# A change to a kernel

A Trainium2 kernel in raw Bass. Each change is traced through the code before it is run; then its result is given, and at the end why.

## The inputs

From the reference program:

~~~python
D_MODEL = 1024
BATCH = 1
SEQ = 512
DEPTH = 2
HEAD_DIM = 64
D_MIX = D_MODEL
DN_HEADS = 6
DN_WIDTH = DN_HEADS * HEAD_DIM
FX_HEADS = 6
FX_WIDTH = FX_HEADS * HEAD_DIM
POOL_GROUPS = 4
POOL_WIDTH = D_MIX - DN_WIDTH - FX_WIDTH
POOL_GROUP_DIM = POOL_WIDTH // POOL_GROUPS
POOL_WINDOWS = (2, 4, 8, 16)
CONV_WIDTH = 4
DN_CHUNK = 64
FX_BLOCK = 128
D_FF = 2816
N_EXPERTS = 8
TOP_K = 2
D_FF_EXPERT = 1536
N_DENSE = (DEPTH + 1) // 2
N_MOE = DEPTH // 2
EPS = 1e-6
N_IN = 4 * DN_WIDTH + 2 * DN_HEADS + 3 * FX_WIDTH + FX_HEADS + POOL_WIDTH
F32 = jnp.float32
DEPTH_2 = 1
CHUNK = 64
N_MEM = 256
A_HEADS = 8
A_HEAD_DIM = 64
A_WIDTH = A_HEADS * A_HEAD_DIM
DECAY_LORA = 64
AAA_LORA = 64
GATE_LORA = 128
LNX_EPS = 64e-5
B_BLOCKS = 8
B_WIDTH = 512
B_BLOCK_DIM = B_WIDTH // B_BLOCKS
B_CONV = 4
LRU_C = 8.0
X_HEADS = 4
X_HEAD_DIM = D_MODEL // X_HEADS
FFN_CONV = 3
NORM_EPS = 1e-6
RWKV_COLS = 3 * A_WIDTH + DECAY_LORA + AAA_LORA + GATE_LORA
_drawn_inputs = setup_inputs
def setup_inputs(seed=0):
    out = dict(first_inputs(seed))
    for name, value in second_inputs(seed + 1).items():
        if name != "x":
            out[name + "_2"] = value
    return out
def setup_inputs(seed=0):
    import zlib
    import numpy as np
    out = dict(_drawn_inputs(seed))
    spreads = {}
    factors = {'fx_qnorm': 3.849,
     'fx_knorm': 3.444,
     'b_in_2': 2.725,
     'k_k_2': 8.0,
     'k_a_2': 3.254,
     'lnx_g_2': 4.09,
     'lnx_b_2': 8.0,
     'conv_b_b_2': 3.892,
     'b_rg_a_2': 8.0,
     'b_rg_x_2': 8.0,
     'norm_x_g_2': 8.0,
     'norm_mem_g_2': 7.849,
     'ffn_conv_b_2': 33.618,
     'norm_ffn_g_2': 8.0}
    for name, (base, spread) in spreads.items():
        noise = np.random.default_rng([zlib.crc32(name.encode()), seed]).standard_normal(out[name].shape)
        drawn = base * np.exp(spread * noise) if base else spread * noise
        out[name] = __import__('jax').numpy.asarray(drawn.astype(out[name].dtype))
    for name, factor in factors.items():
        out[name] = (out[name] * factor).astype(out[name].dtype)
    return out
~~~

## The kernel

This version passes the check below. Parts that the changes do not touch are left out, as marked.

~~~python
import math
from contextlib import ExitStack
import concourse.bass as bass
from concourse import mybir
F32 = mybir.dt.float32
F32R = mybir.dt.float32r
ALU = mybir.AluOpType
ACT = mybir.ActivationFunctionType
AX = mybir.AxisListType
P = 128
T = 512
D = 1024
DT = D // P
TT = T // P
HD = 64
# ... lines 16 to 24 left out
        self.columns = {}
# ... lines 26 to 31 left out
def turn_identity(m, pe, out, n):
    for _ in range(n):
        pe.transpose(out, m.ident[:, :], m.ident[:, :])
# ... lines 35 to 38 left out
    def sb(self, name, shape, dt=F32):
        self.tensors += 1
        return self.enter_context(self.nc.sbuf_tensor(f"{self.what}_{self.tensors}_{name}", shape, dt))
    def banks(self):
        return self.m.all_banks
    def sem(self, name):
        s = self.m.free_sems.pop() if self.m.free_sems else self.nc.alloc_semaphore(f"{name}_{self.what}_{len(self.sems)}")
        self.sems.append(s)
        return s
# ... lines 48 to 55 left out
class Part:
    def __init__(self, sync=None, gpsimd=None, tensor=None, scalar=None, vector=None, start=None, first_tap=None, taps=None,
                 squares=None, sums=None, root=None, scaled=None, steps=None, opened=None):
        self.sync, self.gpsimd, self.tensor, self.scalar, self.vector = sync, gpsimd, tensor, scalar, vector
        self.start, self.first_tap, self.taps, self.squares, self.sums = start, first_tap, taps, squares, sums
        self.root, self.scaled, self.steps, self.opened = root, scaled, steps, opened
# ... lines 62 to 93 left out
    total = sum(len(names) * n for names, _, n, _, _ in params)
    stages = -(-total // P)
    m.early = Early(m, EARLY_AT)
    m.ident = persist.sb("ident", [P, P])
    m.ones = persist.sb("ones", [P, P])
# ... lines 99 to 111 left out
        ps = ph.banks()
        zeroed, filled, const, masked = ph.sem("zeroed"), ph.sem("filled"), ph.sem("const"), ph.sem("masked")
        x_landed = [ph.sem(f"x_landed{t}") for t in range(TT)]
        turned, copied_even, copied_odd = ph.sem("turned"), ph.sem("copied_even"), ph.sem("copied_odd")
        block = ph.enter_context(nc.Block())
        places, at = [], 0
# ... lines 118 to 182 left out
    def __init__(self, m, ph, ps, x, gain, hi, lo, n=T, full=None, rstd=None, keep=None):
# ... lines 184 to 255 left out
        self.tiles, self.hi, self.lo = tiles, hi, lo
# ... lines 257 to 293 left out
        self.rooted, self.scaled, self.rounded, self.done = (ph.sem(f"z_{n}") for n in ("rooted", "scaled", "rounded", "done"))
# ... lines 295 to 297 left out
        act.activation(self.logs, self.logs, ACT.Exp, scale=-0.5).then_inc(self.rooted, 1)
# ... lines 299 to 325 left out
        kt, width, at = sources[0].shape[1], sum(src.shape[2] for src in sources), 0
# ... lines 327 to 336 left out
        self.after, self.tiles_a_group = after, tiles_a_group
# ... lines 338 to 347 left out
        tiles = self.half(q)
# ... lines 349 to 355 left out
    pairs = groups // 2
# ... lines 357 to 376 left out
        ps = ph.banks()
        landed = [[ph.sem(f"landed{s}{q}") for q in range(2)] for s in range(2)]
        first = first and first(ph, ps[:, 7:8])
        rounded, split, full, taken = (ph.sem(s) for s in ("rounded", "split", "full", "taken"))
# ... lines 381 to 392 left out
        at = [[0, 0], [0, 0]]
# ... lines 394 to 401 left out
        def place(j, i, k):
            job = jobs[j]
            slot = (group0[j] + k) % 2
            return slot, i * 2 + (group0[j] + k), [
                i * (16 * job.loads[q]) + (land0[j][slot][q] + 16 * job.loads[q] * (k // 2 + 1)) for q in range(2)]
        def bank(j, k):
            return 4 * ((group0[j] + k) % 2)
# ... lines 409 to 450 left out
        def walk(eng, split_group, empty, before, then, at_first, after_second, extra, opened=None):
# ... lines 452 to 683 left out
    scaled, silu_done, h_done, h_rounded = (ph.sem(n) for n in ("scaled", "silu_done", "h_done", "h_rounded"))
# ... lines 685 to 713 left out
    gate, up, down = m.ins["ffn_gate"][0], m.ins["ffn_up"][0], m.ins["ffn_down"][0]
    half = 11
# ... lines 716 to 725 left out
    m.before = persist.sb("before", [P, CH])
# ... lines 727 to 736 left out
    for base, step, mult in ((0, 1, -HD), (HD - 1, -1, HD)):
# ... lines 738 to 745 left out
    def step(ins):
        nonlocal n
        n += 1
        ins.then_inc(done, 1)
        pool.wait_ge(done, n)
    def keep(view, base, pattern, mult, op=ALU.is_ge, fill=0.0):
        step(pool.affine_select(out=view, in_=view, compare_op=op, fill=fill, base=base, pattern=pattern,
                                channel_multiplier=mult))
# ... lines 754 to 756 left out
        for half in halves:
# ... lines 758 to 760 left out
    for half in halves:
# ... lines 762 to 768 left out
        for half in halves:
# ... lines 770 to 778 left out
    H, pairs = r.heads, r.heads // 2
# ... lines 780 to 784 left out
        ps = ph.banks()
# ... lines 786 to 973 left out
    pairs = r.heads // 2
# ... lines 975 to 978 left out
        ps = ph.banks()
# ... lines 980 to 1098 left out
def turn_part(m, ph, ps, pairs, n=T, banks=8):
    nt = n // P
    tiles = [(src, dst, tile) for src, dst, k in pairs for tile in range(k)]
    turned, kept = ph.sem("turned"), ph.sem("kept")
# ... lines 1103 to 1109 left out
    def vector(dve):
        for k, (_, dst, tile) in enumerate(tiles):
            dve.wait_ge(turned, k + 1)
            dve.tensor_copy(dst[:, :, tile * P:(tile + 1) * P],
                            ps[:, k % banks, 0:n].rearrange("p (t n) -> p t n", t=nt)).then_inc(kept, 1)
    return Part(tensor=tensor, vector=vector)
def turn_phase(m, pairs, n=T):
# ... lines 1117 to 1134 left out
    return Job(groups, nf, load, hi if hi is not None else m.act_hi, lo if lo is not None else m.act_lo, dve, n=more.get("n", T))
def add_job(m, w, ps, nf=2):
# ... lines 1137 to 1156 left out
        ps = ph.banks()
# ... lines 1158 to 1160 left out
        rounded, split, full, taken = (ph.sem(s) for s in ("rounded", "split", "full", "taken"))
# ... lines 1162 to 1167 left out
        N = len(halves)
        bank = lambda g: 4 * (g % 2)
        early_landed = m.early.sent
        landed_by, total = [], [0, 0, 0]
# ... lines 1172 to 1301 left out
    sq_q, sq_k, spare = three(s["a_flat"][:, :]), three(s["z_flat"][:, :]), three(s["bd_flat"][:, :])
# ... lines 1303 to 1308 left out
    row = [ph.sb(f"row{q}", [P, T]) for q in range(2)]
# ... lines 1310 to 1314 left out
    (tap, conv, silu, squared, summed, logged, rooted, normed) = (
        ph.sem(n) for n in ("tap", "conv", "silu", "squared", "summed", "logged", "rooted", "normed"))
    (fsquared, fsummed, flogged, frooted, fnormed) = (
        ph.sem(n) for n in ("fsquared", "fsummed", "flogged", "frooted", "fnormed"))
    g_act, g_dve, rows_done, spread, made, turned, kept = (
        ph.sem(n) for n in ("g_act", "g_dve", "rows_done", "spread", "made", "turned", "kept"))
# ... lines 1321 to 1323 left out
    consts, landed, pooled, p_full, p_kept = (ph.sem(n) for n in ("consts", "landed", "pooled", "p_full", "p_kept"))
# ... lines 1325 to 1377 left out
    def keep(act, n, dst, p, bank=7):
# ... lines 1379 to 1499 left out
    steps = [0]
    def step(dve, ins):
        steps[0] += 1
        ins.then_inc(pooled, 1)
        dve.wait_ge(pooled, steps[0])
    def means(dve, j):
        src, into, other = xp[:, j], spare[:, 0], spare[:, 1]
# ... lines 1507 to 1514 left out
        for rows, total in ((slice(0, HD), into), (slice(HD, P), src)):
# ... lines 1516 to 1594 left out
    def turn(pe, src, p, bank=7):
# ... lines 1596 to 1664 left out
    return Part(sync=sync, gpsimd=gpsimd, scalar=scalar, vector=vector, tensor=tensor, start=start)
def forget_attention_part(m, ph, ps, r, fx, masked):
    H, PIECES = 6, 6 * TT
    q, k, v, v_tok, o_t, q_even, k_even = fx.q, fx.k, fx.v, fx.v_tok, fx.o, fx.q_even, fx.k_even
    prob, prob_t = (m.nc.alloc_sbuf_tensor_at(m.name(n), [P, DT, T], F32, offset=at) for n, at in (("prob", m.hi_at), ("prob_t", m.lo_at)))
    top, total = ph.sb("top", [P, 2, TT]), ph.sb("total", [P, 2, TT])
    v_turned, v_kept, even_copied, even_own, odd_own, odd_keys = (
        ph.sem(s) for s in ("v_turned", "v_kept", "even_copied", "even_own", "odd_own", "odd_keys"))
    scored, causal, topped, exped, inverse, normed, turned, kept, out_full, out_kept = (
        ph.sem(s) for s in ("scored", "causal", "topped", "exped", "inverse", "normed", "turned", "kept", "out_full", "out_kept"))
# ... lines 1675 to 1752 left out
    def scalar(act, n):
        if n == -2:
            copy_even(act, 0)
        if n == -1:
            for p in range(3):
# ... lines 1758 to 1763 stand in the diff
            if h >= 2:
                act.wait_ge(turned, TT * (h - 1))
                act.wait_ge(normed, TT * (h - 1))
            w = (i + 1) * P
            act.activation(prob[:, TT * (h % 2) + i, 0:w], ps[:, 4 + n % 2, 0:w], ACT.Exp, bias=top[:, h % 2, i:i + 1],
                           accum_out=total[:, h % 2, i:i + 1]).then_inc(exped, 1)
# ... lines 1770 to 1778 left out
                copy_even(act, p)
# ... lines 1780 to 1791 stand in the diff
            last = ps[:, 4 + n % 2, i * P:(i + 1) * P]
            dve.tensor_tensor(last, last, m.causal[:, :], ALU.add).then_inc(causal, 1)
            dve.wait_ge(causal, n + 1)
            if n >= 2 * TT:
                dve.wait_ge(exped, n - 2 * TT + 1)
            dve.tensor_reduce(top[:, h % 2, i:i + 1], ps[:, 4 + n % 2, 0:(i + 1) * P], AX.X, ALU.max, negate=True).then_inc(topped, 1)
        if n > LAG + 2 and (n - LAG - 2) % (2 * TT) == 0:
            pair = (n - LAG - 2) // (2 * TT) - 1
            dve.wait_ge(out_full, pair + 1)
            dve.tensor_copy(o_t[:, pair, :], ps[:, 7, :]).then_inc(out_kept, 1)
    part = Part(gpsimd=gpsimd, tensor=tensor, scalar=scalar, vector=vector)
    part.STEPS = PIECES + LAG + 3
    part.exped, part.kept, part.out_kept, part.PIECES, part.PAIRS = exped, kept, out_kept, PIECES, H // 2
    return part
def dn_core_phase(m, layer, r, fx, ready, then):
    nc = m.nc
    pairs, L = 3, 6
    with Phase(m, "core") as ph:
# ... lines 1810 to 1812 left out
        own = lambda p, k: (x, xt)[k][0:HD, p].rearrange("p k t n -> p (k t n)")
        ps = ph.banks()
# ... lines 1815 to 1817 left out
        low, exped = ph.sem("low"), ph.sem("exped")
# ... lines 1819 to 1823 left out
        weighed, squared, summed, logged, rounded, split = (
# ... lines 1825 to 1869 left out
        def _(pe):
# ... lines 1871 to 1963 left out
            for c in range(NCH):
                t, o = c // 2, (c % 2) * CH
                if c == 0:
# ... lines 1967 to 1974 stand in the diff
                if c == NCH - 1:
                    break
                attention.tensor(pe, SCAN + 2 * c)
# ... lines 1978 to 1985 stand in the diff
                attention.tensor(pe, SCAN + 2 * c + 1)
# ... lines 1987 to 2180 left out
            r.last = s.sb("last", [P, 3, NCH])
# ... lines 2182 to 2211 left out
EXPERTS = 8
QUAD = P // 4
SLOTS = P + QUAD
ITEMS = (2 * T + EXPERTS * (SLOTS - 1)) // SLOTS
ITEM_COLS = 16
PICKED = 2 * P
ROUTE_AT = 181_248
class Route:
    EARLY = 6
    GAIN = "norm2_1"
    def __init__(self, m):
# ... lines 2223 to 2225 left out
        self.squared, self.added, self.weighted = (m.nc.alloc_semaphore(f"route_{n}") for n in ("squared", "added", "weighted"))
# ... lines 2227 to 2243 left out
        def vector(dve, j, group):
            if group >= 1:
                dve.wait_ge(job.taken, job.base + group)
                for k in (2 * group - 2, 2 * group - 1):
                    self.weigh(dve, k)
# ... lines 2249 to 2251 left out
        return Part(tensor=lambda pe, j, group, f: None, scalar=scalar, vector=vector, gpsimd=gpsimd)
def route_phase(m, route, x_tok, x_rows, place, lists, table, slots, spare, piece):
    nc = m.nc
    E, N = EXPERTS, ITEM_COLS
    assert ITEMS <= N
    with Phase(m, "route") as ph:
# ... lines 2258 to 2264 stand in the diff
        ints, more_ints = ph.sb("ints", [P, P], mybir.dt.int32), ph.sb("more_ints", [P, 4, QUAD], mybir.dt.int32)
        rows_i, first_i = ph.sb("rows_i", [P, N], mybir.dt.int32), ph.sb("first_i", [P, 1], mybir.dt.int32)
        own_i = ph.sb("own_i", [P, TT, N], mybir.dt.int32)
# ... lines 2268 to 2273 stand in the diff
        mine, shift, before = (ph.sb(n, [P, N]) for n in ("mine", "shift", "before"))
# ... lines 2275 to 2290 stand in the diff
        def _(pool):
            pool.iota(ints[:, :], [[1, P]], base=1, channel_multiplier=0).then_inc(consts, 1)
            pool.iota(more_ints[:, :, :], [[0, 4], [1, QUAD]], base=P + 1, channel_multiplier=0).then_inc(consts, 1)
            pool.iota(rows_i[:, :], [[1, N]], base=0, channel_multiplier=0).then_inc(consts, 1)
            pool.iota(first_i[:, :], [[0, 1]], base=0, channel_multiplier=1).then_inc(consts, 1)
            pool.iota(own_i[:, :, :], [[P, TT], [0, N]], base=0, channel_multiplier=1).then_inc(consts, 1)
# ... lines 2297 to 2305 left out
        def _(sp):
            for t in range(TT):
                sp.wait_ge(kept, 2 * t + 2)
                sp.dma_start(x_rows[t * P:(t + 1) * P, :], x_tok[:, t, :]).then_inc(stored, 16)
            sp.wait_ge(stored, 16 * TT)
        @block.scalar
# ... lines 2312 to 2320 stand in the diff
                    t, half = pieces[n]
                    act.wait_ge(turned, n + 1)
# ... lines 2323 to 2329 stand in the diff
            act.activation(chosen_t[0:E, :], ps[0:E, 7, :], ACT.Copy).then_inc(chosen_kept, 1)
            act.wait_ge(t_full, 3)
            act.wait_ge(filled, 5)
            act.activation(tall[PROB, :], ps[0:E, 1, :], ACT.Copy).then_inc(prob_kept, 1)
# ... lines 2334 to 2338 left out
        def _(pe):
            def turn(n):
# ... lines 2341 to 2343 left out
                for k in range(4):
                    last = pe.transpose(ps[:, 2 + n % RING, k * P:(k + 1) * P], h[:, 4 * half + k, t * P:(t + 1) * P], m.ident[:, :])
                last.then_inc(turned, 1)
            pe.wait_ge(m.early.landed, w_landed)
# ... lines 2348 to 2366 stand in the diff
                    last = pe.transpose(ps[0:E, b, t * P:(t + 1) * P], src[:, t, :], m.ident[:, :])
                last.then_inc(t_full, 1)
            pe.wait_ge(chosen_kept, 1)
            pe.matmul(ps[0:E, 7, :], m.upto[0:E, 0:E], chosen_t[0:E, :], start=True, stop=True).then_inc(nth_full, 1)
            pe.wait_ge(v_done, STEPS["tiles"])
            pe.matmul(ps[0:E, 0, 0:1], m.upto[0:E, 0:E], tiles[0:E, :], start=True, stop=True).then_inc(ended, 1)
# ... lines 2373 to 2378 stand in the diff
                last = pe.matmul(ps[:, 1, t * 3 * N:(t + 1) * 3 * N], tall[0:DEEP, t * P:(t + 1) * P],
                                 wide[0:DEEP, :, :].rearrange("p a n -> p (a n)"), start=True, stop=True)
            last.then_inc(made, 1)
            pe.matmul(ps[0:1, 7, 0:N], expert[0:E, :], wide[0:E, 0, :], start=True, stop=True)
            pe.matmul(ps[0:1, 7, N:N + 1], m.ones[0:E, 0:1], tiles[0:E, :], start=True, stop=True).then_inc(made, 1)
        @block.vector
        def _(dve):
            n = 0
            def step(ins):
                nonlocal n
                n += 1
                ins.then_inc(v_done, 1)
                dve.wait_ge(v_done, n)
            for k in LATE:
# ... lines 2393 to 2427 stand in the diff
            step(dve.tensor_reduce(chosen[:, :, :], above[:, :, :, :], AX.X, ALU.add))
            step(dve.tensor_scalar(chosen[:, :, :], chosen[:, :, :], 2.0, None, ALU.is_lt))
            dve.wait_ge(exped, 1)
            step(dve.tensor_tensor(prob[:, :, :], prob[:, :, :], chosen[:, :, :], ALU.mult))
            step(dve.tensor_reduce(top[:, :], prob[:, :, :], AX.X, ALU.add))
# ... lines 2433 to 2438 stand in the diff
            step(dve.tensor_reduce(tiles[0:E, :], more[0:E, :], AX.X, ALU.add))
# ... lines 2440 to 2445 stand in the diff
            step(dve.tensor_scalar(mine[0:E, :], item[0:E, :], end[0:E, :], None, ALU.is_lt))
            step(dve.tensor_scalar(before[0:E, :], item[0:E, :], begin[0:E, :], None, ALU.is_ge))
# ... lines 2448 to 2460 left out
def experts_phase(m, x_rows, y_rows, place, lists, table, slots, spare, piece, then):
    nc = m.nc
    PAIRS = 3
    A, B = 2 * PAIRS, 4
# ... lines 2465 to 2469 left out
        for half in group:
# ... lines 2471 to 2478 left out
    gate, up = (i_[n].rearrange("o e (k p) f -> p (o e) k f", p=P) for n in ("moe_gate", "moe_up"))
# ... lines 2480 to 2482 left out
    with Phase(m, "experts") as ph:
# ... lines 2484 to 2500 left out
        ps = ph.banks()
# ... lines 2502 to 2520 left out
        def _(sp):
            def load(i, v, e):
                c = v % U
                for q in range(2):
# ... lines 2525 to 2531 left out
                    else:
                        half, part = down_units[c - A]
# ... lines 2534 to 2723 left out
        def _(pe):
# ... lines 2725 to 2731 left out
            def turn_rows(n):
# ... lines 2733 to 2737 left out
                for d in range(DT):
                    last = pe.transpose(ps[:, 3, d * QUAD:(d + 1) * QUAD], xg_o[:, d * P:(d + 1) * P], m.ident[0:QUAD, 0:QUAD])
                last.then_inc(xg_turned, 1)
            pe.nop().then_inc(used, 2)
# ... lines 2742 to 2750 stand in the diff
                    pe.wait_ge(h_done, i * PAIRS + (j + 2))
                    pe.wait_ge(ht_done, i * PAIRS + (j + 1))
# ... lines 2753 to 2757 left out
                def rest_of_slots(v, x, first, begin, end):
                    kt = DT if v < A else 6
                    bank = 4 + (v % 2 if v < A else down_units[v - A][0])
# ... lines 2761 to 2768 left out
                def place_in(v):
                    if v < A:
                        return 0, True, True
                    part = down_units[v - A][1]
                    return 6 * part, part == 0, part == 1
                for v in range(U):
# ... lines 2775 to 2782 left out
                    else:
                        half, part = down_units[v - A]
# ... lines 2785 to 2827 left out
def moe_phase(m, route, then):
    x_rows = m.nc.dram_tensor("x_rows", [T, D], F32).ap()
    y_rows = m.nc.dram_tensor("y_rows", [3 * T, D], F32).ap()
    with Phase(m, "moe") as s:
        place, lists = s.sb("place", [P, TT, ITEM_COLS]), s.sb("lists", [P, TT, ITEM_COLS, 3])
        table, slots = s.sb("table", [1, ITEM_COLS + 1], mybir.dt.int32), s.sb("slots", [P, PICKED])
        spare, piece = s.sb("spare", [P, 2]), s.sb("piece", [P, 2])
# ... lines 2835 to 2838 left out
class SideTiles:
    def __init__(self, m, gain, rstd, weights, rows, at):
        place = lambda name, shape, offset: m.nc.alloc_sbuf_tensor_at(m.name(name), shape, F32, offset=offset)
# ... lines 2842 to 2847 left out
        self.landed, self.stored = ([m.nc.alloc_semaphore(f"{n}{q}") for q in range(2)] for n in ("side_landed", "side_stored"))
        self.weighted, self.full, self.kept, self.scaled = (
            m.nc.alloc_semaphore(n) for n in ("side_weighted", "side_full", "side_kept", "side_scaled"))
# ... lines 2851 to 2860 left out
    def tensor(self, pe, ps, n, steps=range(DT)):
# ... lines 2862 to 2879 left out
def rg_part(m, ph, ps, px, py, hi, lo, rg_w, gx, mult, lora_kept):
    i = m.ins
    N = 4
    wa, wx = rg_w
    xb, ga = (ph.sb(n, [P, N, T]) for n in ("xb", "ga"))
    lam, neg = ph.sb("lam", [P, N]), ph.sb("neg", [P, N])
    gelu, out, landed, conv, lam_a, lam_v, full, sig, v_done, a_done = (
        ph.sem(s) for s in ("gelu", "out", "landed", "conv", "lam_a", "lam_v", "full", "sig", "v_done", "a_done"))
# ... lines 2888 to 2891 left out
    bank = lambda n: n % 6
    def tensor(pe, n):
# ... lines 2894 to 2897 left out
        if n < 6:
            pe.wait_ge(lora_kept, n + 7)
# ... lines 2900 to 2908 stand in the diff
        act.wait_ge(lam_a, 1)
        act.activation(lam[:, :], lam[:, :], ACT.Exp, scale=-1.0).then_inc(lam_a, 1)
        act.wait_ge(lam_a, 2)
        act.activation(lam[:, :], lam[:, :], ACT.Ln, bias=m.ones[:, 0:1]).then_inc(lam_a, 1)
# ... lines 2913 to 2941 left out
    def start(dve):
        for j in range(N):
            dve.tensor_scalar(xb[:, j, :], px[:, j, :], col(m, "conv_b_w_3", j), col(m, "conv_b_b", j), ALU.mult,
                              ALU.add).then_inc(conv, 1)
            for s in range(1, 4):
# ... lines 2947 to 2952 stand in the diff
        dve.tensor_tensor(neg[:, :], lam[:, :], neg[:, :], ALU.subtract).then_inc(lam_v, 1)
# ... lines 2954 to 2961 left out
    def vector(dve):
        n = 1
        def step(ins):
            nonlocal n
            n += 1
            ins.then_inc(v_done, 1)
            dve.wait_ge(v_done, n)
        dve.wait_ge(v_done, 1)
        dve.wait_ge(a_done, 2 * N + 3)
        step(dve.tensor_tensor(mult[:, :, :], mult[:, :, :], px[:, :, :], ALU.mult))
        step(dve.memset(mult[:, :, 0:1], 1.0))
        step(dve.tensor_tensor(xb[:, :, :], xb[:, :, :], mult[:, :, :], ALU.mult))
        dve.wait_ge(gelu, 1)
        for j in range(N):
            step(dve.tensor_tensor_scan(px[:, j, :], ga[:, j, :], xb[:, j, :], 0.0, ALU.mult, ALU.add))
            step(dve.tensor_tensor(xb[:, j, :], px[:, j, :], py[:, j, :], ALU.mult))
        for j in range(N):
# ... lines 2979 to 2985 stand in the diff
    d = m.nc.alloc_sbuf_tensor_at(m.name("shift_d"), [P, 4, T], F32, offset=at)
# ... lines 2987 to 2989 left out
    def vector(dve, j, g):
        if (j, g) not in hooks:
            return
        n = hooks.index((j, g))
        tiles = parts[n]
        first, count = tiles[-1], len(tiles)
        if n == 0:
            dve.wait_ge(job.biased, N)
        else:
            dve.wait_ge(mixed, sum(len(t) for t in parts[:n]))
        x = rw[:, first:first + count]
        dve.tensor_tensor(d[:, 0:count, 1:T], x[:, :, 0:T - 1], x[:, :, 1:T], ALU.subtract).then_inc(diff, 1)
        dve.tensor_scalar(d[:, 0:count, 0:1], x[:, :, 0:1], -1.0, None, ALU.mult).then_inc(diff, 1)
        dve.wait_ge(diff, 2 * n + 2)
        for tile in tiles:
            dve.scalar_tensor_tensor(out=rw[:, tile, :], in0=d[:, tile - first, :], scalar=col(m, "mu_shift", tile), in1=rw[:, tile, :],
                                     op0=ALU.mult, op1=ALU.add).then_inc(mixed, 1)
# ... lines 3007 to 3011 left out
    return Part(tensor=lambda pe, j, g, f: None, scalar=scalar, vector=vector, gpsimd=lambda pool: None)
def rg_and_keys_phase(m, px, py, hi, lo, rw, side, lora, ld, a, g, rg_w, gx, mult, kk, b, bonus):
    with Phase(m, "rg") as ph:
        ps = ph.banks()
# ... lines 3016 to 3022 stand in the diff
            rg.sync(sp)
# ... lines 3024 to 3050 left out
        def _(act):
            up.scalar(act)
            rg.scalar(act, lambda act, n: side.keep(act, ps, n), keys)
            decays.scalar(act)
            side.keep(act, ps, 6)
# ... lines 3056 to 3063 stand in the diff
            keys.products(dve)
            rg.vector(dve)
            keys.bonus(dve)
class LoraWeights:
    def __init__(self, m, at):
# ... lines 3069 to 3071 left out
        self.landed = m.nc.alloc_semaphore("lora_landed")
    def load(self, sp):
        i = self.m.ins
        sp.dma_start(self.wa[0:HD, :], i["w_lora_up_2"][0]).then_inc(self.landed, 16)
        sp.dma_start(self.wa[HD:P, :], i["a_lora_up_2"][0]).then_inc(self.landed, 16)
# ... lines 3077 to 3087 stand in the diff
            lhs, rhs = ((wa[0:HD, cols], rw[0:HD, 12, :]), (wa[HD:P, cols], rw[HD:P, 12, :]), (wg[:, cols], rw[:, 13, :]))[q]
# ... lines 3089 to 3123 stand in the diff
    def __init__(self, m, ph, ps, rw, a, kk, b, bonus_rows):
        self.m, self.r, self.k, self.a, self.kk, self.b, self.rows = m, rw[:, 0:4], rw[:, 4:8], a, kk, b, bonus_rows
        self.one_less = ph.sb("one_less", [P, 4])
        self.sums = ps[:, self.BANK0:self.BANK0 + 4, :]
        self.done, self.rooted, self.summed = (ph.sem(n) for n in ("keys_done", "keys_rooted", "keys_summed"))
# ... lines 3129 to 3132 left out
    def step(self, dve, ins):
        self.n += 1
        ins.then_inc(self.done, 1)
        dve.wait_ge(self.done, self.n)
# ... lines 3137 to 3167 left out
        self.step(dve, dve.scalar_tensor_tensor(out=kk[:, :, :], in0=kk[:, :, :], scalar=-2.0 ** 15, in1=self.rows[:, :, :],
                                                op0=ALU.mult, op1=ALU.mult))
        self.step(dve, dve.scalar_tensor_tensor(out=self.b[:, :, :], in0=kk[:, :, :], scalar=-1.0, in1=self.a[:, :, :],
                                                op0=ALU.mult, op1=ALU.mult))
# ... lines 3172 to 3183 left out
def rw_scale_part(m, ph, rw, run, e, kk, b, bd, kd, last):
    N = 4
    r, k = rw[:, 0:4], rw[:, 4:8]
    v_done = ph.sem("v_done")
    chunks = lambda x: x.rearrange("p j (c t) -> p j c t", t=CH)
    def vector(dve):
        n = 0
        def step(ins):
            nonlocal n
            n += 1
            ins.then_inc(v_done, 1)
            dve.wait_ge(v_done, n)
        later = chunks(kk[:, :, :])[:, :, :, 1:CH].rearrange("p j c t -> p (j c) t")
        before = chunks(e[:, :, :])[:, :, :, 0:CH - 1].rearrange("p j c t -> p (j c) t")
        step(dve.tensor_tensor(later, later, before, ALU.mult))
        step(dve.tensor_copy(last[:, :, :], e[:, :, CH - 1:T:CH]))
        step(dve.tensor_tensor(b[:, :, :], b[:, :, :], run[:, :, :], ALU.mult))
        step(dve.tensor_tensor(k[:, :, :], k[:, :, :], run[:, :, :], ALU.mult))
        step(dve.tensor_tensor(r[:, :, :], r[:, :, :], e[:, :, :], ALU.mult))
        for j in range(N):
            end = last[:, j, :].unsqueeze(2).to_broadcast([P, NCH, CH])
            step(dve.tensor_tensor(chunks(bd[:, :, :])[:, j], chunks(b[:, :, :])[:, j], end, ALU.mult))
            step(dve.tensor_tensor(chunks(kd[:, :, :])[:, j], chunks(k[:, :, :])[:, j], end, ALU.mult))
    return Part(vector=vector, steps=v_done)
def rw_scale_and_turn_phase(m, rw, run, e, kk, b, bd, kd, v, r, side):
    N = 4
    with Phase(m, "rw_scale") as ph:
        ps = ph.banks()
        scale = rw_scale_part(m, ph, rw, run, e, kk, b, bd, kd, r.last)
        turned, kept = ph.sem("turned"), ph.sem("kept")
# ... lines 3214 to 3250 left out
ASIDE_BANKS = (2, 3, 6, 7)
# ... lines 3252 to 3325 left out
    def vector(dve, job, group):
        if (job, group) == (0, -1):
            for j in range(N):
                dve.wait_ge(summed, j + 1)
                dve.scalar_tensor_tensor(out=y[:, j, :], in0=bank(j), scalar=-1.0 / HD, in1=y[:, j, :], op0=ALU.mult,
                                         op1=ALU.add).then_inc(centred, 1)
        if (job, group) == (0, 1):
            for j in range(N):
                dve.wait_ge(rooted, j + 1)
                dve.scalar_tensor_tensor(out=y[:, j, :], in0=y[:, j, :], scalar=col(m, "lnx_g", j), in1=sq[:, j, :],
                                         op0=ALU.mult, op1=ALU.mult).then_inc(normed, 1)
            for j in range(N):
                dve.wait_ge(weighed, j + 1)
                dve.wait_ge(normed, j + 1)
                dve.scalar_tensor_tensor(out=y[:, j, :], in0=y[:, j, :], scalar=col(m, "lnx_b", j), in1=v[:, j, :],
                                         op0=ALU.add, op1=ALU.add).then_inc(shifted, 1)
            for j in range(N):
                dve.wait_ge(shifted, j + 1)
                dve.tensor_tensor(y[:, j, :], y[:, j, :], g[:, j, :], ALU.mult).then_inc(gated, 1)
        if (job, group) == (0, 2):
            for j in range(N):
                dve.wait_ge(rounded, j + 1)
                dve.tensor_tensor(lo[:, j, :], y[:, j, :], hi[:, j, :].bitcast(F32), ALU.subtract).then_inc(lo_done, 1)
        if (job, group) == (3, 2):
            for k in range(DT):
                dve.wait_ge(mem_rounded, 2 * (k // 2) + 2)
                dve.scalar_tensor_tensor(out=mem_lo[:, k, :], in0=mem_bank(k), scalar=col(m, "norm_mem_g", k),
                                         in1=mem_hi[:, k, :].bitcast(F32), op0=ALU.mult, op1=ALU.subtract).then_inc(mem_done, 1)
# ... lines 3354 to 3512 left out
def cross_attention_phase(m, q, k, v_tok, o_t, then):
    nc = m.nc
    H, M = 4, 256
# ... lines 3516 to 3621 left out
def cross_mixer(m, q, k, mem_hi, mem_lo, o_at):
    i = m.ins
    M = 256
# ... lines 3625 to 3640 left out
def conv_ffn_phase(m, last):
# ... lines 3642 to 3644 left out
    def all_jobs(ph, ps, norm):
        buffers, conv, wide, result = swiglu_buffers(ph, half), ph.sb("conv", [P, T]), ph.sb("wide", [P, T]), []
        for s in range(2):
# ... lines 3648 to 3660 left out
            def gate_of(eng, g, b, n, gated=gated, tap=tap, param=param):
                eng.tensor_tensor(wide[:, :], ps[:, b, :], norm.rstd[:, :], ALU.mult).then_inc(gated, 1)
                eng.wait_ge(tap[0], n)
                for d in (1, 2):
                    if d == 2:
                        eng.wait_ge(tap[1], n * 2 - 1)
                    ins = eng.scalar_tensor_tensor(out=conv[:, d:T], in0=wide[:, 0:T - d], scalar=param(f"ffn_conv_w_{2 - d}", g),
# ... lines 3668 to 3675 left out
class LastNorm:
    def __init__(self, m, gain):
# ... lines 3678 to 3680 left out
        self.squared, self.weighted, self.added = (m.nc.alloc_semaphore(f"last_{n}") for n in ("squared", "weighted", "added"))
# ... lines 3682 to 3790 left out
~~~

## The check

Each version is built for the chip and then run in the instruction-level simulator with its race detector on. The run must end, and the outputs must be finite and agree with the reference within bounds. A version can fail by a data race, a semaphore race, a deadlock, NaN or inf, wrong values, a read of memory that it has not written, or a refusal by the build. The simulator fills memory that was never written with NaN and refuses most reads of bytes that still belong to an earlier tile. The race detector takes semaphore waits and drains, with what follows from them, as order. Queue order serves between TensorE's matmuls and transposes, except in the row-tile case below; on another engine it does not order a compute instruction's write after an earlier compute instruction's read, whatever the distance. It also counts as data races, when nothing orders them, two engines on one PSUM bank and 32-partition quadrant, reads included; two matmuls from different row tiles of one tiling mode into one bank and quadrant; and two Pool instructions in which different Q7 cores both read or both write the same 16 partitions, the cores being counted from each operand's start partition. A wait on an engine's compute instruction covers its earlier compute instructions. Most reads of SBUF or PSUM bytes last written under another tensor's name are refused, padding included.

## Change 1, to the kernel above

~~~diff
--- before.py
+++ after.py
@@ -1758,6 +1758,11 @@
                 act.wait_ge(v_turned, p + 1)
                 act.activation(v_tok[:, :, p * P:(p + 1) * P], ps[:, 4 + p % 2, :].rearrange("p (t n) -> p t n", t=TT),
                                ACT.Copy).then_inc(v_kept, 1)
+        if 0 <= n - 1 < PIECES:
+            h, i = (n - 1) // TT, (n - 1) % TT
+            row = prob[:, TT * (h % 2) + i, 0:(i + 1) * P]
+            act.wait_ge(inverse, n)
+            act.activation(row, row, ACT.Copy, scale=total[:, h % 2, i:i + 1]).then_inc(normed, 1)
         if 0 <= n < PIECES:
             h, i = n // TT, n % TT
             act.wait_ge(topped, n + 1)
@@ -1780,12 +1785,8 @@
     def vector(dve, n):
         if 0 <= n - 1 < PIECES:
             h, i = (n - 1) // TT, (n - 1) % TT
-            w = (i + 1) * P
             dve.wait_ge(exped, n)
             dve.reciprocal(total[:, h % 2, i:i + 1], total[:, h % 2, i:i + 1]).then_inc(inverse, 1)
-            dve.wait_ge(inverse, n)
-            row = prob[:, TT * (h % 2) + i, 0:w]
-            dve.tensor_scalar(row, row, total[:, h % 2, i:i + 1], None, ALU.mult).then_inc(normed, 1)
         if 0 <= n < PIECES:
             h, i = n // TT, n % TT
             dve.wait_ge(scored, n + 1)
@@ -1967,8 +1968,8 @@
                     pe.wait_ge(w_kept, pairs)
                 if c:
                     pe.wait_ge(s_new, c + 1)
-                    for k in range(2):
-                        for p in range(pairs):
+                    for p in range(pairs):
+                        for k in range(2):
                             last = pe.matmul(ps[o:o + CH, k, p * HD:(p + 1) * HD], r.w_t[rows(k), p, c * CH:(c + 1) * CH],
                                              r.states[rows(k), c, p, :], start=True, stop=True)
                     last.then_inc(u_full, 1)
@@ -1978,8 +1979,8 @@
                 pe.wait_ge(u_new, c + 1)
                 if c == 0:
                     pe.wait_ge(tz_kept, pairs)
-                for k in range(2):
-                    for p in range(pairs):
+                for p in range(pairs):
+                    for k in range(2):
                         last = pe.matmul(ps[rows(k), 2 + c % 2, p * HD:(p + 1) * HD], r.bd_tok[o:o + CH, t, cols(p, k)],
                                          r.u_tok[o:o + CH, t, cols(p, k)], start=p == 0, stop=p == pairs - 1, skip_group_check=True)
                 last.then_inc(s_full, 1)
@@ -2258,7 +2259,7 @@
         h, acc = route.h, route.ring[:, 0, :]
         w = m.early.view(DT, E)
         w_landed = m.early.sent
-        root_tok, length_tok, no_root = ph.sb("root_tok", [P, TT]), ph.sb("length_tok", [P, TT]), ph.sb("no_root", [P, 1])
+        root_tok, length_tok, no_root = ph.sb("root_tok", [P, TT]), ph.sb("length_tok", [P, TT]), ph.sb("no_root", [P, 2])
         logits, prob, chosen = (ph.sb(n, [P, TT, E]) for n in ("logits", "prob", "chosen"))
         top = ph.sb("top", [P, TT])
         above, ties, lower = (ph.sb(n, [P, TT, E, E]) for n in ("above", "ties", "lower"))
@@ -2268,6 +2269,7 @@
         item, expert = ph.sb("item", [P, N]), ph.sb("expert", [P, 1])
         chosen_t, run = ph.sb("chosen_t", [P, T]), ph.sb("run", [P, T])
         tall, wide = ph.sb("tall", [P, T]), ph.sb("wide", [P, 3, N])
+        by_expert = ph.sb("by_expert", [P, P])
         LIMITS = -(-T // SLOTS)
         tiles, begin, end = (ph.sb(n, [P, 1]) for n in ("tiles", "begin", "end"))
         limits, more = (ph.sb(n, [P, LIMITS]) for n in ("limits", "more"))
@@ -2275,16 +2277,18 @@
         RUN, PROB, NTH, ONE = (slice(32 * q, 32 * q + E) for q in range(4))
         DEEP = 3 * 32 + E
         ps = ph.banks()
-        consts, filled, summed, root, logits_full, centred, exped, turned, kept, stored = (
-            ph.sem(n) for n in ("consts", "filled", "summed", "root", "logits_full", "centred", "exped", "turned", "kept", "stored"))
+        consts, filled, summed, root, full, by_expert_done, logits_full, centred, exped, turned, kept, stored = (
+            ph.sem(n) for n in ("consts", "filled", "summed", "root", "full", "by_expert_done", "logits_full", "centred", "exped", "turned",
+                                "kept", "stored"))
         v_done, t_full, chosen_kept, prob_kept, nth_full, nth_kept, ended, made = (
             ph.sem(n) for n in ("v_done", "t_full", "chosen_kept", "prob_kept", "nth_full", "nth_kept", "ended", "made"))
         block = ph.enter_context(nc.Block())
         pieces = [(t, half) for t in range(TT) for half in range(2)]
         RING = 5
+        TURNS = (16, 8)
         LATE = range(route.EARLY, DT)
         STEPS, n = {}, 0
-        for name, steps in (("root", 12 + 2), ("prob", 2 + 4 + 4), ("tiles", 3), ("wide", 10)):
+        for name, steps in (("logits", 4), ("root", 5), ("prob", 8), ("tiles", 9), ("wide", 13)):
             n += steps
             STEPS[name] = n
         @block.gpsimd
@@ -2312,9 +2316,10 @@
         def _(act):
             for k in LATE:
                 route.square(act, k)
-            act.activation(no_root[:, :], m.ones[:, 0:1], ACT.Sqrt)
+            act.activation(no_root[:, 0:1], m.ones[:, 0:1], ACT.Sqrt)
             act.wait_ge(summed, 1)
             act.activation(length_tok[:, :], ps[:, 0, 0:TT], ACT.Sqrt, scale=1.0 / D, bias=m.eps[:, 0:1]).then_inc(root, 1)
+            act.activation(no_root[:, 1:2], m.ones[:, 0:1], ACT.Exp)
             act.wait_ge(v_done, STEPS["root"])
             def keep(some):
                 for n in some:
@@ -2323,7 +2328,7 @@
                     act.activation(x_tok[:, t, half * BANK:(half + 1) * BANK], ps[:, 2 + n % RING, :], ACT.Copy,
                                    scale=root_tok[:, t:t + 1]).then_inc(kept, 1)
             keep(range(0, 1))
-            act.wait_ge(centred, 3)
+            act.wait_ge(centred, 1)
             act.activation(prob[:, :, :], prob[:, :, :], ACT.Exp).then_inc(exped, 1)
             keep(range(1, 4))
             act.wait_ge(t_full, 2)
@@ -2348,19 +2353,25 @@
             for k in range(DT):
                 pe.wait_ge(route.weighted, k + 1)
                 for t in range(TT):
-                    last = pe.matmul(ps[:, 7, t * E:(t + 1) * E], h[:, k, t * P:(t + 1) * P], w[:, k, :], start=k == 0 and t == 0,
-                                     stop=k == DT - 1 and t == TT - 1, skip_group_check=True)
-            last.then_inc(logits_full, 1)
+                    last = pe.matmul(ps[t * QUAD:t * QUAD + E, 7, 0:P], w[:, k, :], h[:, k, t * P:(t + 1) * P], start=k == 0,
+                                     stop=k == DT - 1, skip_group_check=True)
+            last.then_inc(full, 1)
             for n in range(2):
                 turn(n)
+            pe.wait_ge(by_expert_done, 1)
+            for t in range(TT):
+                of_tile = slice(t * QUAD, t * QUAD + E)
+                last = pe.transpose(ps[:, 4 + t, 0:E], by_expert[of_tile, :], m.ident[of_tile, of_tile])
+            last.then_inc(logits_full, 1)
             pe.wait_ge(route.added, DT - 1)
             for t in range(TT):
                 last = pe.matmul(ps[:, 0, t:t + 1], acc[:, t * P:(t + 1) * P], m.ones[:, 0:1], start=True, stop=True)
             last.then_inc(summed, 1)
+            pe.wait_ge(v_done, STEPS["logits"])
             for n in range(2, 5):
                 turn(n)
             pe.wait_ge(root, 1)
-            turn_identity(m, pe, ps[:, 1, 0:P], 6)
+            turn_identity(m, pe, ps[:, 1, 0:P], TURNS[0])
             pe.wait_ge(v_done, STEPS["prob"])
             for b, src in ((0, chosen), (7, chosen), (1, prob)):
                 for t in range(TT):
@@ -2373,6 +2384,7 @@
             for n in range(5, 8):
                 turn(n)
             pe.wait_ge(prob_kept, 1)
+            turn_identity(m, pe, ps[:, 5, 0:P], TURNS[1])
             pe.wait_ge(nth_kept, 1)
             pe.wait_ge(v_done, STEPS["wide"])
             for t in range(TT):
@@ -2393,35 +2405,26 @@
                 route.weigh(dve, k)
             for k in LATE:
                 route.add(dve, k)
+            dve.wait_ge(full, 1)
+            dve.tensor_copy(by_expert[:, :], ps[:, 7, 0:P]).then_inc(by_expert_done, 1)
             dve.wait_ge(consts, 5)
-            step(dve.tensor_copy(spare[:, 0:1], first_i[:, :]))
-            step(dve.tensor_scalar(spare[:, 1:2], spare[:, 0:1], float(P), None, ALU.add))
-            step(dve.tensor_scalar(piece[:, 0:1], spare[:, 0:1], float(QUAD), None, ALU.is_ge))
-            for q in (2, 3):
-                step(dve.scalar_tensor_tensor(out=piece[:, 0:1], in0=spare[:, 0:1], scalar=float(q * QUAD), in1=piece[:, 0:1],
-                                              op0=ALU.is_ge, op1=ALU.add))
-            step(dve.tensor_scalar(piece[:, 1:2], piece[:, 0:1], 4.0, None, ALU.add))
-            step(dve.tensor_copy(lists[:, :, :, 0], own_i[:, :, :]))
-            step(dve.tensor_copy(slots[:, 0:P], ints[:, :]))
-            step(dve.tensor_copy(slots[:, P:PICKED].rearrange("p (c n) -> p c n", c=4), more_ints[:, :, :]))
             step(dve.tensor_copy(item[:, :], rows_i[:, :]))
             step(dve.tensor_copy(expert[:, :], first_i[:, :]))
             step(dve.tensor_scalar(limits[:, :], item[:, 0:LIMITS], float(SLOTS), None, ALU.mult))
+            spread = lambda ap: ap.unsqueeze(2).to_broadcast([P, TT, E])
+            own = logits[:, :, :].unsqueeze(3).to_broadcast([P, TT, E, E])
+            other = logits[:, :, :].unsqueeze(2).to_broadcast([P, TT, E, E])
             dve.wait_ge(logits_full, 1)
-            step(dve.tensor_copy(logits[:, :, :], ps[:, 7, 0:TT * E].rearrange("p (t e) -> p t e", t=TT)))
+            step(dve.tensor_copy(logits[:, :, :], ps[:, 4:4 + TT, 0:E]))
+            assert n == STEPS["logits"]
+            step(dve.tensor_reduce(top[:, :], logits[:, :, :], AX.X, ALU.max))
+            step(dve.tensor_tensor(prob[:, :, :], logits[:, :, :], spread(top[:, :]), ALU.subtract))
+            step(dve.tensor_tensor(above[:, :, :, :], other, own, ALU.is_gt))
+            step(dve.tensor_tensor(ties[:, :, :, :], other, own, ALU.is_equal))
             dve.wait_ge(root, 1)
             step(dve.reciprocal(root_tok[:, :], length_tok[:, :]))
             assert n == STEPS["root"]
-            spread = lambda ap: ap.unsqueeze(2).to_broadcast([P, TT, E])
-            dve.tensor_reduce(top[:, :], logits[:, :, :], AX.X, ALU.max).then_inc(centred, 1)
-            dve.wait_ge(centred, 1)
-            dve.tensor_tensor(prob[:, :, :], logits[:, :, :], spread(top[:, :]), ALU.subtract).then_inc(centred, 1)
-            dve.wait_ge(centred, 2)
             dve.tensor_tensor(prob[:, :, :], prob[:, :, :], spread(root_tok[:, :]), ALU.mult).then_inc(centred, 1)
-            own = logits[:, :, :].unsqueeze(3).to_broadcast([P, TT, E, E])
-            other = logits[:, :, :].unsqueeze(2).to_broadcast([P, TT, E, E])
-            step(dve.tensor_tensor(above[:, :, :, :], other, own, ALU.is_gt))
-            step(dve.tensor_tensor(ties[:, :, :, :], other, own, ALU.is_equal))
             dve.wait_ge(filled, 5)
             step(dve.tensor_tensor(ties[:, :, :, :], ties[:, :, :, :], lower[:, :, :, :], ALU.mult))
             step(dve.tensor_tensor(above[:, :, :, :], above[:, :, :, :], ties[:, :, :, :], ALU.add))
@@ -2433,6 +2436,13 @@
             step(dve.reciprocal(top[:, :], top[:, :]))
             step(dve.tensor_tensor(prob[:, :, :], prob[:, :, :], spread(top[:, :]), ALU.mult))
             assert n == STEPS["prob"]
+            step(dve.tensor_copy(spare[:, 0:1], first_i[:, :]))
+            step(dve.tensor_scalar(spare[:, 1:2], spare[:, 0:1], float(P), None, ALU.add))
+            step(dve.tensor_scalar(piece[:, 0:1], spare[:, 0:1], float(QUAD), None, ALU.is_ge))
+            for q in (2, 3):
+                step(dve.scalar_tensor_tensor(out=piece[:, 0:1], in0=spare[:, 0:1], scalar=float(q * QUAD), in1=piece[:, 0:1],
+                                              op0=ALU.is_ge, op1=ALU.add))
+            step(dve.tensor_scalar(piece[:, 1:2], piece[:, 0:1], 4.0, None, ALU.add))
             dve.wait_ge(t_full, 1)
             step(dve.tensor_tensor_scan(run[0:E, :], m.ones[0:E, 0:1].to_broadcast([E, T]), ps[0:E, 0, :], 0.0, ALU.mult, ALU.add))
             step(dve.tensor_scalar(more[0:E, :], limits[0:E, :], run[0:E, T - 1:T], None, ALU.is_lt))
@@ -2440,6 +2450,9 @@
             assert n == STEPS["tiles"]
             dve.wait_ge(chosen_kept, 1)
             step(dve.tensor_tensor(tall[RUN, :], run[0:E, :], chosen_t[0:E, :], ALU.mult))
+            step(dve.tensor_copy(lists[:, :, :, 0], own_i[:, :, :]))
+            step(dve.tensor_copy(slots[:, 0:P], ints[:, :]))
+            step(dve.tensor_copy(slots[:, P:PICKED].rearrange("p (c n) -> p c n", c=4), more_ints[:, :, :]))
             dve.wait_ge(ended, 1)
             step(dve.tensor_copy(end[0:E, :], ps[0:E, 0, 0:1]))
             step(dve.tensor_tensor(begin[0:E, :], end[0:E, :], tiles[0:E, :], ALU.subtract))
@@ -2742,9 +2755,9 @@
             pe.nop().then_inc(raw_used, HALVES)
             pe.nop().then_inc(h_turned, 1)
             pe.nop().then_inc(silu_done, 1)
-            turn_identity(m, pe, ps[:, 7, 0:P], 10)
+            turn_identity(m, pe, ps[:, 7, 0:P], 6)
             list_slots(0)
-            turn_identity(m, pe, ps[:, 7, 0:P], 52)
+            turn_identity(m, pe, ps[:, 7, 0:P], 56)
             turn_rows(0)
             with pe.Fori(0, items(pe)) as i:
                 def turn(j):
@@ -2900,9 +2913,8 @@
         else:
             pe.wait_ge(sig, n - 5)
         w = wx if n >= N else wa
-        pe.matmul(ps[0:HD, bank(n), :], w[0:HD, j, :], xb[0:HD, j, :], start=True, stop=True).then_inc(full, 1)
-        pe.wait_ge(full, 2 * n + 1)
-        pe.matmul(ps[HD:P, bank(n), :], w[HD:P, j, :], xb[HD:P, j, :], start=True, stop=True).then_inc(full, 1)
+        for half in (slice(0, HD), slice(HD, P)):
+            pe.matmul(ps[half, bank(n), :], w[half, j, :], xb[half, j, :], start=True, stop=True).then_inc(full, 1)
     def scalar(act, keep, keys):
         act.activation(py[:, :, :], py[:, :, :], ACT.Gelu_apprx_tanh).then_inc(gelu, 1)
         act.activation(lam[:, :], lam_cols, ACT.Abs).then_inc(lam_a, 1)
@@ -2947,6 +2959,7 @@
                 dve.wait_ge(conv, 4 * j + s)
                 dve.scalar_tensor_tensor(out=xb[:, j, s:T], in0=px[:, j, 0:T - s], scalar=col(m, f"conv_b_w_{3 - s}", j),
                                          in1=xb[:, j, s:T], op0=ALU.mult, op1=ALU.add).then_inc(conv, 1)
+    def lambdas(dve):
         dve.tensor_scalar(neg[:, :], lam_cols, 0.0, None, ALU.min).then_inc(lam_v, 1)
         dve.wait_ge(lam_v, 1)
         dve.wait_ge(lam_a, 3)
@@ -2979,7 +2992,7 @@
             dve.wait_ge(out, j + 1)
             step(dve.tensor_tensor(lo[:, j, :], xb[:, j, :], hi[:, j, :].bitcast(F32), ALU.subtract))
     part = Part(sync=sync, tensor=tensor, scalar=scalar, start=start, vector=vector, scaled=gated, steps=sig)
-    part.v_done = v_done
+    part.v_done, part.lambdas = v_done, lambdas
     return part
 def shift_beside(m, ph, rw, job, at):
     N = 14
@@ -3016,7 +3029,7 @@
         up = lora_part(m, ph, ps, rw, ld, a, g, lora)
         rg = rg_part(m, ph, ps, px, py, hi, lo, rg_w, gx, mult, up.steps)
         keys = KeysPart(m, ph, ps, rw, a, kk, b, bonus)
-        decays = decays_part(m, ph, ld, gx, mult, up.scaled, rg.v_done)
+        decays = decays_part(m, ph, ld, gx, mult, up.steps, rg.v_done)
         block = ph.enter_context(m.nc.Block())
         @block.sync
         def _(sp):
@@ -3056,8 +3069,8 @@
         @block.vector
         def _(dve):
             rg.start(dve)
-            up.vector(dve)
             keys.squares(dve, up.steps)
+            rg.lambdas(dve)
             keys.lengths(dve)
             rg.scaled(dve)
             decays.vector(dve)
@@ -3077,11 +3090,13 @@
         sp.dma_start(self.wg[:, :], i["g_lora_up_2"][0]).then_inc(self.landed, 16)
 def lora_part(m, ph, ps, rw, ld, a, g, lora):
     wa, wg = lora.wa, lora.wg
-    full, kept, scaled = (ph.sem(s) for s in ("lora_full", "lora_kept", "lora_scaled"))
+    full, kept = (ph.sem(s) for s in ("lora_full", "lora_kept"))
+    def place(n):
+        return (n % 2, n // 2) if n < 8 else (2, n - 8)
     def tensor(pe):
         pe.wait_ge(lora.landed, 48)
         for n in range(12):
-            q, j = n // 4, n % 4
+            q, j = place(n)
             cols = slice(j * P, (j + 1) * P)
             if n >= 6:
                 pe.wait_ge(kept, n - 5)
@@ -3089,35 +3104,29 @@
             pe.matmul(ps[:, n % 6, :], lhs, rhs, start=True, stop=True).then_inc(full, 1)
     def scalar(act):
         for n in range(12):
-            q, j = n // 4, n % 4
+            q, j = place(n)
             act.wait_ge(full, n + 1)
             if q == 2:
                 act.activation(g[:, j, :], ps[:, n % 6, :], ACT.Copy).then_inc(kept, 1)
             else:
                 dst, name = ((ld, "w0"), (a, "a0"))[q]
                 act.activation(dst[:, j, :], ps[:, n % 6, :], ACT.Sigmoid, bias=col(m, name, j)).then_inc(kept, 1)
-    def vector(dve):
-        for j in range(4):
-            dve.wait_ge(kept, j + 1)
-            dve.tensor_scalar(ld[:, j, :], ld[:, j, :], -math.exp(-0.5), None, ALU.mult).then_inc(scaled, 1)
-    part = Part(tensor=tensor, scalar=scalar, vector=vector, steps=kept)
-    part.scaled = scaled
-    return part
-def decays_part(m, ph, ld, run, e, ld_scaled, rg_steps):
-    N = 4
+    return Part(tensor=tensor, scalar=scalar, steps=kept)
+def decays_part(m, ph, ld, run, e, lora_kept, rg_steps):
+    N, RATE = 4, math.exp(-0.5)
     GATED, MULT_READ = 1, 4
     scanned, raised = ph.sem("decays_scanned"), ph.sem("decays_raised")
     def vector(dve):
-        dve.wait_ge(ld_scaled, N)
+        dve.wait_ge(lora_kept, 8)
         dve.wait_ge(rg_steps, GATED)
         for j in range(N):
             dve.tensor_tensor_scan(run[:, j, :], m.reset[:, :], ld[:, j, :], 0.0, ALU.mult, ALU.add).then_inc(scanned, 1)
     def scalar(act):
         act.wait_ge(scanned, N)
         act.wait_ge(rg_steps, MULT_READ)
-        act.activation(e[:, :, :], run[:, :, :], ACT.Exp).then_inc(raised, 1)
+        act.activation(e[:, :, :], run[:, :, :], ACT.Exp, scale=-RATE).then_inc(raised, 1)
         act.wait_ge(raised, 1)
-        act.activation(run[:, :, :], run[:, :, :], ACT.Exp, scale=-1.0).then_inc(raised, 1)
+        act.activation(run[:, :, :], run[:, :, :], ACT.Exp, scale=RATE).then_inc(raised, 1)
     return Part(scalar=scalar, vector=vector)
 class KeysPart:
     BANK0 = 2
~~~

### Trace

1. The hunks in order.
- Attention `scalar`/`vector`: the row scaling by `total` moves from DVE to ACT; semaphores `inverse`, `normed`.
- Core: loops over `p` and `k` swapped in the u matmuls (banks 0, 1) and the state matmuls (banks 2, 3).
- Route: `no_root` becomes [P, 2]; new `by_expert` [P, P]; new semaphores `full`, `by_expert_done`; `STEPS` redone; `centred` falls from 3 to 1; logits come out expert-major in bank 7 and are transposed into banks 4 to 7; warm-up transposes in banks 1 and 5; constant steps move.
- Experts: warm-ups 10/52 become 6/56, bank 7.
- rg: the wait between two half matmuls goes; `lambdas` is split from `start`.
- Lora: `place(n)` interleaves; the `ld` scaling is removed; decays use RATE.

2. Attention, step n. ACT runs `act.wait_ge(inverse, n)`, then Copy in place with a [P,1] scale. Trip n=1: DVE waits `exped` 1, takes the reciprocal, `inverse` 1; ACT then reads the row its own exp wrote. Is that read ordered? `inverse` 1 follows `exped` 1, so yes. Trip n=8 (h=2, i=0): ACT scales piece 7 first, giving `normed` 8, then the exp waits `turned` 4 and `normed` 4, so row and `total` slot 0 of head 0 are free. Last, n=24=PIECES: ACT waits `inverse` 24, which DVE gives in its own step 24. Could ACT now block DVE? DVE's `inverse` n needs only `exped` n, from ACT step n-1, and the old wait `topped` n+1 already stood behind the same DVE reciprocal. No cycle there. PE's own wait on `normed` lies in left-out lines.

3. Core u matmuls: order is now p0k0, p0k1, p1k0, and so on. Do different row tiles meet in one bank? Row tile `rows(k)` writes bank k, so they stay apart. Each has start and stop True on its own 64 columns. `u_full` sits on p2k1, the last issued; matmuls complete in program order.

4. State matmuls: `start=p == 0` for each k clears bank 2+c%2 in the quadrants of `rows(k)` only. The Trainium skill's PSUM page gives the zero region as bank by written quadrants, so p0k1 does not disturb p0k0. For p=1 and 2 the bits of their columns are clear and they overwrite. Both k use the row tile `o`. Sound.

5. Route logits: `ps[t*QUAD:t*QUAD + E, 7, 0:P]`, partitions 0-7, 32-39, 64-71, 96-103. Operands are w[:,k,:] (128 by 8) and h (128 by 128): output [8,128]. Start at k=0 clears only its own quadrant, so four accumulations can be open together. All have K=128, one row tile.

6. `dve.tensor_copy(by_expert[:, :], ps[:, 7, 0:P])` reads all 128 partitions, but only 8 per quadrant are fresh. Are the other 24 unwritten? `ph.banks()` returns `m.all_banks`, one name in every phase, and earlier phases fill bank 7 on all partitions (attention copies `ps[:, 7, :]` out). The bytes are old and finite, and the start clears bits, not data. The transposes then read only `by_expert[of_tile, :]`. This closes, though it leans on earlier contents.

7. Transposes: in [8,128], identity block [8,8] on the diagonal at 32t, out `ps[:, 4 + t, 0:E]` [128,8]. Row tiles 0, 32, 64, 96 write banks 4, 5, 6, 7: no shared bank. For t=3, bank 7 was read by DVE; `by_expert_done` 1 orders that. The DVE copy from banks 4 to 7 gives logits [P, TT, E] as before. Next writes of these banks: turn(2..4) go to banks 4, 5, 6 after `v_done` 4; bank 7 waits `STEPS["prob"]`. turn(0), turn(1) use banks 2 and 3.

8. Counts. item, expert, limits, logits = 4. top, prob, above, ties, reciprocal = 5, total 9. ties, above, chosen, is_lt, prob, top, reciprocal, prob = 8, total 17. spare 2, piece 1, q 2, piece 1, scan, more, tiles = 9, total 26. wide 10+3 = 13, total 39. The asserts agree.

9. Route cycle check. DVE waits `full`, which needs `weighted` 8, given earlier by DVE. PE waits `by_expert_done`, then `added` 7, issued before DVE's `full` wait. ACT needs `summed`, gives `root`; PE's wait for `v_done` 4 does not need `root`. DVE gets 9 after `root`. ACT's wait for 9, then `centred` 1, follow. No cycle.

10. Softmax data: `prob` is subtracted in a waited step, multiplied after `root_tok` is waited, and `centred` 1 releases ACT's exp. DVE touches `prob` again only after `exped` 1. The unwaited multiply shares no written bytes with the ties step after it. ACT's new Exp into `no_root[:, 1:2]` touches its own column.

11. `turn_identity(m, pe, ps[:, 5, 0:P], TURNS[1])`: bank 5 held turn(3), read by ACT in `keep(range(1, 4))` before `prob_kept`; PE waits `prob_kept` 1. turn(5..7) use banks 2, 3, 4. The bank is free. The moved writes to `spare`, `piece`, `lists`, `slots` keep waited steps; the first `lists` and `slots` consumers are after them or in left-out lines. Added space is about 516 B; the total cannot be formed. The experts' warm-up total remains 62 in bank 7.

12. rg halves: row tile 0 writes partitions 0-63, row tile 64 writes 64-127 of one bank, now unordered. Is that a bank conflict? The check names one bank and quadrant; these are quadrants 0,1 against 2,3. The PSUM page of the Trainium skill measured the two-row-tile collision within one bank by quadrant, though it also quotes a stricter vendor sentence. Under the stated check it closes. `full` still climbs by two in order.

13. Lora: n=0..7 gives (w,0),(a,0),(w,1),(a,1),...; `a[j]` arrives at `kept` 2j+2 rather than j+5. A consumer waiting on j+5 still has it, as 2j+2 ≤ j+5 for j ≤ 3. All `ld` is ready at 8, which decays waits. Adjacent row tiles use different banks n%6. Bank reuse waits `kept` n-5, and rg's n+7 matches bank n. Sound.

14. Decays: the scan is linear in `ld`, so run = S; exp(-RATE·S) and exp(RATE·S) equal the old e and run. `raised` still orders the in-place exp; `MULT_READ` 4 is unchanged. No printed later use of `ld` appears.

15. `rg.lambdas` after `keys.squares`: squares is handed `up.steps`, which ACT gives before any `lam_v` wait. ACT's `lam_a` 3 precedes `lambdas` and needs no DVE. The body of squares is left out; nothing printed makes it need ACT work behind `lam_v`.

16. Forecast: no fault was found. The riskiest new access is the DVE copy of whole bank 7 into `by_expert`, closed by the single `m.all_banks` name and by `by_expert[of_tile, :]` using only fresh rows; next is the pair of rg row tiles, closed by disjoint quadrants. The version should pass.

Verdict before the run: it passes the check (chance of passing: 75 in 100).

### Result

The version passed the check. It also gave the right result on a Trainium2 chip.

## Why change 1 passed

A near version failed with a data race:

~~~text
PsumBankConflict: PSUM bank conflict (core 0): PE WRITE(psum) and the earlier PE WRITE(psum) both use PSUM bank 7, partitions 0-31, and nothing orders them: the earlier instruction is PE instruction #5989 and engine PE is only synchronized with PE instructions through #5980. PSUM collision: two Tensor Engine matmuls from different row tiles (stationary operands at SBUF partitions 0 and 32, tiling mode 32x128) write the same PSUM bank quadrant (partitions 0-127 and 0-127) without ordering. The PE array runs different row tiles of one tiling mode concurrently; on trn2 this is NRT error 1004 (PSUM_COLLISION) at 4 or more fp32 columns per matmul and silently wrong sums at 1-2 columns.
[cut]
~~~

From that version to this one (the hunks that bear on the fault; 3 others are left out):

~~~diff
--- before.py
+++ after.py
@@ -2289,5 +2289,5 @@
         LATE = range(route.EARLY, DT)
         STEPS, n = {}, 0
-        for name, steps in (("root", 9), ("prob", 8), ("tiles", 9), ("wide", 13)):
+        for name, steps in (("logits", 4), ("root", 5), ("prob", 8), ("tiles", 9), ("wide", 13)):
             n += steps
             STEPS[name] = n
@@ -2362,5 +2362,5 @@
             for t in range(TT):
                 of_tile = slice(t * QUAD, t * QUAD + E)
-                last = pe.transpose(ps[:, 7, t * E:(t + 1) * E], by_expert[of_tile, :], m.ident[of_tile, of_tile])
+                last = pe.transpose(ps[:, 4 + t, 0:E], by_expert[of_tile, :], m.ident[of_tile, of_tile])
             last.then_inc(logits_full, 1)
             pe.wait_ge(route.added, DT - 1)
@@ -2368,4 +2368,5 @@
                 last = pe.matmul(ps[:, 0, t:t + 1], acc[:, t * P:(t + 1) * P], m.ones[:, 0:1], start=True, stop=True)
             last.then_inc(summed, 1)
+            pe.wait_ge(v_done, STEPS["logits"])
             for n in range(2, 5):
                 turn(n)
@@ -2415,5 +2416,6 @@
             other = logits[:, :, :].unsqueeze(2).to_broadcast([P, TT, E, E])
             dve.wait_ge(logits_full, 1)
-            step(dve.tensor_copy(logits[:, :, :], ps[:, 7, 0:TT * E].rearrange("p (t e) -> p t e", t=TT)))
+            step(dve.tensor_copy(logits[:, :, :], ps[:, 4:4 + TT, 0:E]))
+            assert n == STEPS["logits"]
             step(dve.tensor_reduce(top[:, :], logits[:, :, :], AX.X, ALU.max))
             step(dve.tensor_tensor(prob[:, :, :], logits[:, :, :], spread(top[:, :]), ALU.subtract))
~~~

The four small transposes are the delicate place. `by_expert[of_tile, :]` starts at SBUF partitions 0, 32, 64 and 96, so each transpose runs on its own row tile. Each also writes all 128 partitions of its output.

The near version sent them all to `ps[:, 7, t * E:(t + 1) * E]`. Its message names exactly this: bank 7, stationary partitions 0 and 32, tiling mode 32x128, with no order between them. Separate columns do not help. The deciding rule is in the message and on the PSUM page of the Trainium skill: two row tiles of one tiling mode may not write one bank and quadrant unordered. TensorE queue order does not serve there.

Here `ps[:, 4 + t, 0:E]` gives each row tile its own bank, 4 to 7. That makes banks 4, 5 and 6 live until DVE copies `ps[:, 4:4 + TT, 0:E]`, while turn(2) to turn(4) write the same three banks. `pe.wait_ge(v_done, STEPS["logits"])`, with the value 4, holds those turns until the copy, which is the fourth step, is done. What would happen without that wait was not run.

The expert-major matmuls before them share bank 7 safely: all use K=128, and each writes its own quadrant.

The trace in hindsight. The forecast was right. Step 7 decided it: it paired row tiles 0, 32, 64, 96 with banks 4 to 7 and found the waits that free those banks. Recounted: the step totals 4, 9, 17, 26, 39; turn(3) in bank 5; lora `a[j]` at `kept` 2j+2. The pass settles for the checker that the two rg row tiles in disjoint quadrants of one bank (step 12) are allowed, and that the whole read of bank 7 (step 6) is accepted. Step 6 rested partly on left-out earlier phases, step 15 on the unprinted body of `keys.squares`, and step 2 left PE's wait on `normed` open. Step 16 ranked the bank 7 read as riskiest, though the near run failed at the transposes.

To carry over. When a change adds transposes or matmuls whose stationary operands start at different 32-partition rows, check that no two unordered ones of one tiling mode write the same PSUM bank and quadrant, even in separate columns. If they are spread over more banks, check that the next writer of each bank waits for its reader.
